# A change to a kernel

A Trainium2 kernel in raw Bass. Each change is traced through the code before it is run; then its result is given, and at the end why.

## The inputs

From the reference program:

~~~python
D_MODEL = 1024
BATCH = 1
SEQ = 1024
DEPTH = 2
POOL_WIDTH = 512
POOL_WINDOWS = (2, 4, 8, 16)
POOL_GROUP = POOL_WIDTH // len(POOL_WINDOWS)
CONV_WIDTH = 512
CONV_K = 3
AB_IN = 2 * POOL_WIDTH + 4 * CONV_WIDTH
AB_MIX = POOL_WIDTH + CONV_WIDTH
MLA_HEADS = 16
QK_NOPE = 64
QK_ROPE = 32
V_HEAD = 64
Q_LORA = 768
KV_LORA = 256
QK_HEAD = QK_NOPE + QK_ROPE
MLA_WIDTH = MLA_HEADS * V_HEAD
C_IN = Q_LORA + KV_LORA + QK_ROPE + MLA_WIDTH
ROPE_THETA = 10000.0
Q_BLOCK = 128
EPS = 1e-6
N_EVEN = (DEPTH + 1) // 2
N_ODD = DEPTH // 2
kernel_name = "hybrid_pool_shortconv_mla_trunk"
_drawn_inputs = setup_inputs
def setup_inputs(seed: int = 0) -> dict:
    key = jax.random.key(seed)
    ks = jax.random.split(key, 17)
    nrm = jax.random.normal
    f32 = jnp.float32
    x = nrm(ks[0], (BATCH, SEQ, D_MODEL), f32)
    offset = jax.random.randint(ks[1], (BATCH, 1), 0, 1024, dtype=jnp.int32)
    positions = (offset + jnp.arange(SEQ, dtype=jnp.int32)[None, :]).astype(jnp.int32)
    return {
        "x": x,
        "positions": positions,
        "norm_ab": 1.0 + 0.02 * nrm(ks[2], (N_EVEN, D_MODEL), f32),
        "w_in_ab": nrm(ks[3], (N_EVEN, D_MODEL, AB_IN), f32) * D_MODEL ** -0.5,
        "pool_w": nrm(ks[4], (N_EVEN, len(POOL_WINDOWS), POOL_GROUP, POOL_GROUP), f32) * POOL_GROUP ** -0.5,
        "pool_scale": 1.0 + 0.1 * nrm(ks[5], (N_EVEN, POOL_WIDTH), f32),
        "conv_w": nrm(ks[6], (N_EVEN, CONV_K, CONV_WIDTH), f32) * CONV_K ** -0.5,
        "w_out_ab": nrm(ks[7], (N_EVEN, AB_MIX, D_MODEL), f32) * AB_MIX ** -0.5,
        "norm_c": 1.0 + 0.02 * nrm(ks[8], (N_ODD, D_MODEL), f32),
        "w_in_c": nrm(ks[9], (N_ODD, D_MODEL, C_IN), f32) * D_MODEL ** -0.5,
        "q_lat_norm": 1.0 + 0.02 * nrm(ks[10], (N_ODD, Q_LORA), f32),
        "w_uq": nrm(ks[11], (N_ODD, Q_LORA, MLA_HEADS * QK_HEAD), f32) * Q_LORA ** -0.5,
        "kv_lat_norm": 1.0 + 0.02 * nrm(ks[12], (N_ODD, KV_LORA), f32),
        "w_ukv": nrm(ks[13], (N_ODD, KV_LORA, MLA_HEADS * (QK_NOPE + V_HEAD)), f32) * KV_LORA ** -0.5,
        "q_head_norm": 1.0 + 0.02 * nrm(ks[14], (N_ODD, QK_HEAD), f32),
        "k_head_norm": 1.0 + 0.02 * nrm(ks[15], (N_ODD, QK_HEAD), f32),
        "w_out_c": nrm(ks[16], (N_ODD, MLA_WIDTH, D_MODEL), f32) * MLA_WIDTH ** -0.5,
    }
def setup_inputs(seed=0):
    import zlib
    import numpy as np
    out = dict(_drawn_inputs(seed))
    spreads = {}
    factors = {'norm_ab': 3.122,
     'norm_c': 8.0,
     'q_lat_norm': 8.0,
     'kv_lat_norm': 8.0,
     'q_head_norm': 8.0,
     'k_head_norm': 8.0}
    for name, (base, spread) in spreads.items():
        noise = np.random.default_rng([zlib.crc32(name.encode()), seed]).standard_normal(out[name].shape)
        drawn = base * np.exp(spread * noise) if base else spread * noise
        out[name] = __import__('jax').numpy.asarray(drawn.astype(out[name].dtype))
    for name, factor in factors.items():
        out[name] = (out[name] * factor).astype(out[name].dtype)
    return out
~~~

## The kernel

This version passes the check below. Parts that the changes do not touch are left out, as marked.

~~~python
from contextlib import ExitStack
import concourse.bass as bass
import numpy as np
from concourse import mybir
F32 = mybir.dt.float32
F32R = mybir.dt.float32r
I32 = mybir.dt.int32
F16 = mybir.dt.float16
ACT = mybir.ActivationFunctionType
ALU = mybir.AluOpType
AX_X = mybir.AxisListType.X
P = 128
BANK = 512
S = 1024
D = 1024
NT = S // P
NK = D // P
WINDOWS = (2, 4, 8, 16)
GROUPS = len(WINDOWS)
MIX = 512
AB_IN = 6 * MIX
CONV_K = 3
HEADS, NOPE, ROPE, VH = 16, 64, 32, 64
QKH = NOPE + ROPE
HALF = ROPE // 2
Q_LORA, KV_LORA = 768, 256
KQ, KKV = Q_LORA // P, KV_LORA // P
# ... lines 28 to 37 left out
BLK = 2 * P
# ... lines 39 to 43 left out
KVG, QG = HPG * (NOPE + VH), HPG * QKH
GROUP_W = KKV * KVG + KQ * QG
def f32(ap):
    return ap.bitcast(F32)
def by_tile(dram):
    return dram.rearrange("(t p) c -> p t c", p=P)
class Chain:
    def __init__(self, eng, sem, base=0):
        self.eng, self.sem, self.base, self.n = eng, sem, base, 0
    def __call__(self, ins):
        self.n += 1
        ins.then_inc(self.sem, 1)
        self.eng.wait_ge(self.sem, self.base + self.n)
# ... lines 57 to 60 left out
        link(nc.vector.tensor_tensor(t, y, y, ALU.mult))
        link(nc.vector.scalar_tensor_tensor(t, t, -0.5, x, ALU.mult, ALU.mult))
        link(nc.vector.scalar_tensor_tensor(y, t, 1.5, y, ALU.add, ALU.mult))
def three_passes(nc, out, w_hi, w_lo, a_hi, a_lo, first, last):
    nc.tensor.matmul(out, w_hi, a_hi, start=first, stop=False)
    nc.tensor.matmul(out, w_hi, a_lo, start=False, stop=False)
    return nc.tensor.matmul(out, w_lo, a_hi, start=False, stop=last)
def phase(nc, name):
    ctx = ExitStack()
    def sb(n, shape, dt=F32):
        return ctx.enter_context(nc.sbuf_tensor(f"{name}_{n}", shape, dt))
    def ps(n, shape):
        return ctx.enter_context(nc.psum_tensor(f"{name}_{n}", shape, F32))
# ... lines 74 to 80 stand in the diff
        w_at = nc.sbuf_base
        w = sb("w", [P, FIRST, NK, P])
        w_lo = nc.alloc_sbuf_tensor_at("mix_w_lo", [P, FIRST, NK, P], F32R, offset=w_at)
        w_hi = sb("w_hi", [P, FIRST, NK, P], F32R)
        pw = sb("pw", [P, GROUPS, P])
        pw_hi = sb("pw_hi", [P, P], F32R)
        pw_lo = sb("pw_lo", [P, P], F32R)
        scl = sb("scl", [P, GROUPS])
        cw = sb("cw", [P, CONV_K, GROUPS])
        u = sb("u", [P, S])
        za = sb("za", [P, S])
        hb = sb("hb", [P, S])
        bb = sb("bb", [P, S])
# ... lines 94 to 97 left out
        d_lo_at = nc.sbuf_base
        d_lo = sb("d_lo", [P, S], F32R)
        ones = nc.alloc_sbuf_tensor_at("mix_ones", [P, P], F32, offset=d_lo_at)
        rstd_all = sb("rstd_all", [P, S])
        count = sb("count", [P, max(WINDOWS)])
        inv = sb("inv", [P, max(WINDOWS)])
        head = sb("head", [P, max(WINDOWS)])
        gam = sb("gam", [P, NK])
        ms = sb("ms", [P, NT])
        rstd = sb("rstd", [P, NT])
        tmp = sb("tmp", [P, NT])
        x_sb = y
        proj = ps("proj", [P, FIRST, S])
        pooled = ps("pooled", [P, S])
        w_loaded = [sem(f"w_loaded{n}") for n in range(FIRST)]
        filled, shaped, gamma_in = sem("filled"), sem("shaped"), sem("gamma_in")
        x_in = [sem(f"x_in{k}") for k in range(NK)]
        x_high, x_done = sem("x_high"), sem("x_done")
        act_squared, pool_squared, added = sem("act_squared"), sem("pool_squared"), sem("added")
        summed, spread_ready, spread, rstd_set = sem("summed"), sem("spread_ready"), sem("spread"), sem("rstd_set")
        small = [sem(f"small{n}") for n in range(3)]
        hi_done, lo_done, proj_ready, evacuated = sem("hi_done"), sem("lo_done"), sem("proj_ready"), sem("evacuated")
        silued = sem("silued")
        counted, d_ready, pool_ready, mixed = sem("counted"), sem("d_ready"), sem("pool_ready"), sem("mixed")
        chain, pw_high, pw_done = sem("chain"), sem("pw_high"), sem("pw_done")
        N = 6 * GROUPS
# ... lines 124 to 129 stand in the diff
            @block.sync
            def _(sp):
                def load_x(k):
                    sp.dma_start(x_sb[:, k, :], x_t[k * P:(k + 1) * P, :]).then_inc(x_in[k], 16)
                def load(m, j, col):
# ... lines 135 to 141 stand in the diff
                load_x(1)
                first(2)
# ... lines 144 to 155 stand in the diff
                pool.wait_ge(filled, 3)
                nc.gpsimd.affine_select(out=ident[:], in_=ident[:], compare_op=ALU.not_equal, fill=1.0,
                                        base=0, pattern=[[-1, P]], channel_multiplier=1).then_inc(shaped, 1)
                tri = mask[:, S - P:S]
                nc.gpsimd.affine_select(out=tri, in_=tri, compare_op=ALU.is_ge, fill=MASKED,
                                        base=0, pattern=[[-1, P]], channel_multiplier=1)
                nc.gpsimd.iota(count[:], pattern=[[1, max(WINDOWS)]], base=1, channel_multiplier=0,
                               allow_small_or_imprecise_dtypes=True).then_inc(counted, 1)
                for k in range(ACT_SQ, NK):
                    pool.wait_ge(x_in[k], 16)
                    if k >= 6:
                        pool.wait_ge(added, k - 5)
                    nc.gpsimd.tensor_tensor(square_of(k)[:], x_sb[:, k, :], x_sb[:, k, :], ALU.mult).then_inc(pool_squared, 1)
            @block.scalar
            def _(act):
                with nc.allow_non_contiguous_dma(reason="a few scalars per channel"):
                    act.dma_start(gam[:], gamma.rearrange("(k p) -> p k", p=P)).then_inc(gamma_in, 16)
# ... lines 173 to 180 stand in the diff
                        act.wait_ge(gamma_in, 16)
                    nc.scalar.activation(act_hi[:, k, :], x_sb[:, k, :], ACT.Copy, scale=gam[:, k:k + 1]).then_inc(x_high, 1)
                def square(k):
                    nc.scalar.activation(square_of(k)[:], x_sb[:, k, :], ACT.Square).then_inc(act_squared, 1)
                for k in range(NK):
                    x_split(k)
                    if k < FIRST:
# ... lines 188 to 193 stand in the diff
                    act.dma_start(cw[:], conv_w.rearrange("k (g p) -> p k g", p=P)).then_inc(small[2], 16)
                act.wait_ge(spread, 1)
                nc.scalar.activation(rstd_all[:], pooled[:], ACT.Copy).then_inc(rstd_set, 1)
                act.wait_ge(small[0], 16)
                for m in range(N):
                    if m % 6 == 0:
                        if m:
# ... lines 201 to 208 stand in the diff
            @block.vector
            def _(dve):
                nc.vector.memset(ident[:], 0.0).then_inc(filled, 1)
                nc.vector.memset(mask[:], 0.0).then_inc(filled, 1)
# ... lines 213 to 219 stand in the diff
                    nc.vector.scalar_tensor_tensor(act_lo[:, k, :], x_sb[:, k, :], gam[:, k:k + 1], f32(act_hi[:, k, :]),
                                                   ALU.mult, ALU.subtract).then_inc(x_done, 1)
                def add_square(k):
                    total = sums[:, 0]
                    if k < ACT_SQ:
                        dve.wait_ge(act_squared, k + 1)
                    else:
                        dve.wait_ge(pool_squared, k - ACT_SQ + 1)
                    if k > 1:
                        dve.wait_ge(added, k - 1)
                    nc.vector.tensor_tensor(total, square_of(0)[:] if k == 1 else total, square_of(k)[:],
                                            ALU.add).then_inc(added, 1)
                dve.wait_ge(gamma_in, 16)
                for k in range(NK):
                    x_low(k)
                    if k < FIRST:
                        low(k)
# ... lines 237 to 242 stand in the diff
                diagonal = sums[:, 1].rearrange("p (t c) -> p t c", t=NT)
                dve.wait_ge(shaped, 1)
                nc.vector.tensor_tensor(diagonal, ident[:].unsqueeze(1).to_broadcast([P, NT, P]),
                                        rstd[:].unsqueeze(2).to_broadcast([P, NT, P]), ALU.mult).then_inc(spread_ready, 1)
                dve.wait_ge(counted, 1)
                dve.wait_ge(small[1], 16)
                dve.wait_ge(small[2], 16)
                dve.wait_ge(rstd_set, 1)
                def pool_sums(g, m):
                    win = WINDOWS[g]
                    src, n = u, 0
                    step = 1
                    while step < win:
                        dst = sums[:, n % 2]
# ... lines 257 to 263 stand in the diff
                    other = sums[:, n % 2]
                    link(nc.vector.scalar_tensor_tensor(other[:, win:], src[:, win:], 1.0 / win, u[:, win:],
                                                        ALU.mult, ALU.subtract))
                    link(nc.vector.tensor_tensor(other[:, :win], head[:, :win], u[:, :win], ALU.subtract))
                    link(nc.vector.tensor_copy(d_hi[:], other))
                    nc.vector.tensor_tensor(d_lo[:], other, f32(d_hi[:]), ALU.subtract).then_inc(d_ready, 1)
                def conv(g):
                    ch, acc = sums[:, 0], sums[:, 1]
                    dve.wait_ge(d_ready, g + 1)
                    link(nc.vector.tensor_tensor(ch, cb[:], hb[:], ALU.mult))
                    link(nc.vector.tensor_scalar(acc, ch, cw[:, 2, g:g + 1], None, ALU.mult))
                    for k in (1, 0):
                        lag = CONV_K - 1 - k
                        link(nc.vector.scalar_tensor_tensor(acc[:, lag:], ch[:, :S - lag], cw[:, k, g:g + 1],
# ... lines 278 to 284 stand in the diff
                    nc.vector.tensor_tensor(dest[m % 6][:], proj[:, m % FIRST], rstd_all[:], ALU.mult).then_inc(evacuated, 1)
                    if m % 6 == 1:
                        dve.wait_ge(evacuated, m + 1)
                        dve.wait_ge(pw_high, g + 1)
                        nc.vector.tensor_tensor(pw_lo[:], pw[:, g], f32(pw_hi[:]), ALU.subtract).then_inc(pw_done, 1)
                        pool_sums(g, m + 2)
                    if m % 6 == 4:
                        dve.wait_ge(evacuated, m + 1)
                        conv(g)
                        dve.wait_ge(pool_ready, g + 1)
                        dve.wait_ge(silued, 2 * g + 1)
                        nc.vector.scalar_tensor_tensor(y[:, g, :], pooled[:], scl[:, g:g + 1], za[:],
                                                       ALU.mult, ALU.mult).then_inc(mixed, 1)
                    if m % 6 == 5:
                        dve.wait_ge(silued, 2 * g + 2)
# ... lines 300 to 308 stand in the diff
                        m = 6 * g + j
                        pe.wait_ge(lo_done, m + 1)
# ... lines 311 to 317 stand in the diff
                def pool_map(g):
                    pe.wait_ge(pw_done, g + 1)
                    pe.wait_ge(d_ready, g + 1)
                    if not isinstance(g, int):
                        pe.wait_ge(mixed, g)
                    for c in range(2):
                        cols = slice(c * BANK, (c + 1) * BANK)
                        last = three_passes(nc, pooled[:, cols], pw_hi[:], pw_lo[:],
                                            d_hi[:, cols], d_lo[:, cols], True, True)
                    last.then_inc(pool_ready, 1)
                def token_sums():
                    pe.wait_ge(added, NK - 1)
                    for t in range(NT):
                        last = nc.tensor.matmul(pooled[:, t:t + 1], sums[:, 0, t * P:(t + 1) * P], ones[:, 0:1],
                                                start=True, stop=True)
                    last.then_inc(summed, 1)
                def spread_rstd():
                    pe.wait_ge(spread_ready, 1)
                    for c in range(2):
                        cols = slice(c * BANK, (c + 1) * BANK)
                        last = nc.tensor.matmul(pooled[:, cols], ones[:], sums[:, 1, cols], start=True, stop=True)
                    last.then_inc(spread, 1)
                for k in range(NK):
                    pe.wait_ge(x_done, k + 1)
                    for j in range(FIRST):
                        if k == 0:
                            pe.wait_ge(lo_done, j + 1)
                        for c in range(2):
                            last = project(j, k, c)
                        if k == NK - 1:
                            last.then_inc(proj_ready, 1)
# ... lines 349 to 352 left out
                project_group(0, FIRST)
                with pe.Fori(1, GROUPS) as g:
                    project_group(g, 0)
class Weights:
    def __init__(self, nc, keep, name):
        self.nc = nc
        self.w = keep.enter_context(nc.sbuf_tensor(f"{name}_w", [P, 2, NK, P], F32))
        self.w_hi = keep.enter_context(nc.sbuf_tensor(f"{name}_w_hi", [P, 2, NK, P], F32R))
        self.w_lo = keep.enter_context(nc.sbuf_tensor(f"{name}_w_lo", [P, 2, NK, P], F32R))
        self.w_loaded = [keep.enter_context(nc.semaphore(f"{name}_w_loaded{n}")) for n in range(2)]
        self.hi_done = keep.enter_context(nc.semaphore(f"{name}_hi_done"))
        self.lo_done = keep.enter_context(nc.semaphore(f"{name}_lo_done"))
    def load(self, sp, w_in, m, slot, col):
        sp.wait_ge(self.lo_done, m + 1)
        sp.dma_start(self.w[:, slot], w_in.rearrange("(k p) n -> p k n", p=P)[:, :, col]).then_inc(
            self.w_loaded[slot], 16)
    def high(self, act, m, proj_ready=None):
        act.wait_ge(self.w_loaded[m % 2], 16 * (m // 2 + 1))
        if proj_ready is not None:
            act.wait_ge(proj_ready, m + 1)
        self.nc.scalar.activation(self.w_hi[:, m % 2], self.w[:, m % 2], ACT.Copy).then_inc(self.hi_done, 1)
    def low(self, dve, m):
        dve.wait_ge(self.hi_done, m + 1)
        self.nc.vector.tensor_tensor(self.w_lo[:, m % 2], self.w[:, m % 2], f32(self.w_hi[:, m % 2]),
                                     ALU.subtract).then_inc(self.lo_done, 1)
def output_projection(nc, name, features, res_dram, dest, w, w_hi, w_lo, w_in, norm=None, following=None):
    ctx, sb, ps, sem = phase(nc, name)
    with ctx:
# ... lines 381 to 389 left out
        if norm:
            gamma, ident, act_hi, act_lo = norm
            gam = sb("gamma", [P, D])
# ... lines 393 to 402 left out
        with nc.Block() as block:
            @block.sync
            def _(sp):
                def load(t):
                    n = t % SLOTS
                    sp.dma_start(res[:, n, :], res_dram[t * P:(t + 1) * P, :]).then_inc(res_in[n], 16)
                for t in range(SLOTS):
                    load(t)
                if following:
                    for m in range(2):
                        following[1].load(sp, following[0], m, m, slice(m * P, (m + 1) * P))
                for t in range(NT):
# ... lines 415 to 417 left out
                    if t and t - 1 + SLOTS < NT:
# ... lines 419 to 422 left out
                        load(before + SLOTS)
# ... lines 424 to 426 left out
            def _(act):
                if norm:
                    act.dma_start(gam[:], gamma.to_broadcast([P, D])).then_inc(gamma_in, 16)
                def split_features(t, ks=slice(0, NK)):
                    if t >= 2:
                        act.wait_ge(projected, t - 1)
                    nc.scalar.activation(a_hi[:, t % 2, ks], features[:, ks, t * P:(t + 1) * P],
                                         ACT.Copy).then_inc(a_high, 1)
                split_features(0, slice(0, NK // 2))
                for k in range(NK):
                    if k == 1:
                        split_features(0, slice(NK // 2, NK))
                    act.wait_ge(w_in, 16 * NK)
                    nc.scalar.activation(w_hi[:, k, :], w[:, k, :], ACT.Copy).then_inc(w_high, 1)
                split_features(1)
                for t in range(NT):
# ... lines 443 to 450 left out
                    if norm:
                        act.wait_ge(turned, t + 1)
                        nc.scalar.activation(act_hi[:, :, t * P:(t + 1) * P], tp[:], ACT.Copy).then_inc(act_high, 1)
                    if following and t in (2, 3):
                        following[1].high(act, t - 2)
            @block.vector
            def _(dve):
# ... lines 458 to 460 left out
                def low_features(t, half=1):
                    ks = slice(0, NK) if t else slice(half * NK // 2, (half + 1) * NK // 2)
                    dve.wait_ge(a_high, t + half + 1)
                    nc.vector.tensor_tensor(a_lo[:, t % 2, ks], features[:, ks, t * P:(t + 1) * P],
                                            f32(a_hi[:, t % 2, ks]), ALU.subtract).then_inc(a_done, 1)
                low_features(0, 0)
                for k in range(NK):
# ... lines 468 to 470 left out
                    nc.vector.tensor_tensor(w_lo[:, k, :], w[:, k, :], f32(w_hi[:, k, :]),
# ... lines 472 to 476 left out
                for t in range(NT):
# ... lines 478 to 481 left out
                    if norm:
                        one = slice(t, t + 1)
# ... lines 484 to 490 left out
                    if norm:
                        dve.wait_ge(act_high, t + 1)
                        cols = slice(t * P, (t + 1) * P)
                        nc.vector.tensor_tensor(act_lo[:, :, cols], tp[:], f32(act_hi[:, :, cols]),
                                                ALU.subtract).then_inc(act_done, 1)
                    if following and t in (2, 3):
                        following[1].low(dve, t - 2)
            @block.tensor
            def _(pe):
                def transpose(t):
# ... lines 501 to 503 left out
                    for k in range(NK):
                        last = nc.tensor.transpose(tp[:, k], xn[:, k * P:(k + 1) * P], ident[:])
                    last.then_inc(turned, 1)
                for t in range(NT):
                    pe.wait_ge(a_done, t + 2 if t else 1)
                    pe.wait_ge(added, t + 1)
                    for k in range(NK):
# ... lines 511 to 516 left out
                        for c in range(2):
                            cols = slice(c * BANK, (c + 1) * BANK)
                            last = three_passes(nc, out[:, t % 2, cols], a_hi[:, t % 2, k], a_lo[:, t % 2, k],
                                                w_hi[:, k, cols], w_lo[:, k, cols], k == 0, k == NK - 1)
                    last.then_inc(projected, 1)
                if following:
                    early, ps_next = following[1], following[2]
                    pe.wait_ge(act_done, NT // 2)
                    for m in range(2):
                        pe.wait_ge(early.lo_done, m + 3)
                        pe.wait_ge(added, NT + 1 + m)
                        for k in range(NK):
                            if m and k == 3:
                                transpose(NT - 1)
                            three_passes(nc, ps_next[:, m, :BANK], early.w_hi[:, m, k], early.w_lo[:, m, k],
                                         act_hi[:, k, :BANK], act_lo[:, k, :BANK], k == 0, k == NK - 1)
def latent_projection(nc, w_in, positions, q_lat_g, kv_lat_g, q_head_g, k_head_g, ident, act_hi, act_lo,
                      latent, gate, rms_qkv, q_tab, k_rope, k_rope_ss, gain, score_scale, rms_v, v_unscale, weights,
                      proj, w_ukv, w_uq, w_next, w_next_in):
    ctx, sb, ps, sem = phase(nc, "lat")
    with ctx:
        w_hi, w_lo, lo_done = weights.w_hi, weights.w_lo, weights.lo_done
# ... lines 539 to 569 left out
        proj_ready, evacuated = sem("proj_ready"), sem("evacuated")
# ... lines 571 to 575 left out
        LAT = KQ + KKV
        N = LAT + 1 + NK
        TOP_AT, SPREAD_AT = 2 * NT + P, 2 * NT + 2 * P
        with nc.Block() as block:
            @block.sync
            def _(sp):
                with sp.Fori(1, LAT // 2) as i:
                    for e in range(2):
                        weights.load(sp, w_in, 2 * i + e, e, bass.ds(sp.snap(i * 2 * P + e * P), P))
                for k in range(KKV):
                    sp.dma_start(w_next[0][:, k, :], w_ukv[k * P:(k + 1) * P, :KVG]).then_inc(w_next_in, 16)
                for k in range(KQ):
                    sp.dma_start(w_next[1][:, k, :], w_uq[k * P:(k + 1) * P, :QG]).then_inc(w_next_in, 16)
                weights.load(sp, w_in, LAT, 0, slice(LAT * P, LAT * P + P))
                with sp.Fori(0, NK // 2) as i:
                    for e in range(2):
                        weights.load(sp, w_in, 2 * i + LAT + 1 + e, 1 - e, bass.ds(sp.snap(i * 2 * P + Z_COL + e * P), P))
# ... lines 593 to 606 left out
            def _(act):
# ... lines 608 to 616 left out
                for m in range(N):
                    if 1 <= m < N - 1:
                        weights.high(act, m + 1, proj_ready)
                    act.wait_ge(proj_ready, m + 3)
                    src = proj[:, m % 2]
# ... lines 622 to 627 left out
                    if m < LAT:
                        nc.scalar.activation(latent[:, m, :], src, ACT.Copy, scale=gam[:, m:m + 1])
# ... lines 630 to 642 left out
                    elif m == LAT:
                        nc.scalar.activation(krt[0:ROPE, :], src[0:ROPE, :], ACT.Copy).then_inc(evacuated, 1)
# ... lines 645 to 647 left out
            def _(dve):
# ... lines 649 to 656 left out
                for which, quarter in ((0, 0.0), (1, 0.25)):
                    r = red[:, which]
# ... lines 659 to 663 left out
                    if which:
# ... lines 665 to 667 left out
                    weights.low(dve, 2 + which)
# ... lines 669 to 680 left out
                for which, tab in ((0, q_tab), (1, ktab)):
                    g1, g2 = head_g[:, which, NOPE:NOPE + HALF], head_g[:, which, NOPE + HALF:]
                    for n, (g, f) in enumerate(((g1, cos), (g2, sin), (g1, sin), (g2, cos))):
                        link(nc.vector.tensor_tensor(tab[:, n], f, by_token(g), ALU.mult))
                for m in range(4, LAT + 6):
                    weights.low(dve, m)
# ... lines 687 to 705 left out
                for m in range(LAT + 6, N):
                    weights.low(dve, m)
# ... lines 708 to 717 left out
                nc.vector.tensor_tensor(top_diag[0:VGROUPS, :], ident[0:VGROUPS, 0:VGROUPS],
# ... lines 719 to 726 left out
            def _(pe):
                def tile(m, slot, chunks=range(2)):
                    pe.wait_ge(lo_done, m + 3)
                    pe.wait_ge(evacuated, m + 1)
                    for c in chunks:
                        for k in range(NK):
                            cols = slice(c * BANK, (c + 1) * BANK)
                            last = three_passes(nc, proj[:, slot, cols], w_hi[:, slot, k], w_lo[:, slot, k],
                                                act_hi[:, k, cols], act_lo[:, k, cols], k == 0, k == NK - 1)
                    last.then_inc(proj_ready, 1)
                pe.sem_inc(proj_ready, 2)
# ... lines 738 to 751 left out
                for t in range(NT):
                    last = nc.tensor.transpose(turned_ps[:, t], krt[0:ROPE, t * P:(t + 1) * P],
                                               ident[0:ROPE, 0:ROPE])
                last.then_inc(small_ready, 1)
# ... lines 756 to 758 left out
                tile(N - 2, 1)
                pe.wait_ge(peaked, 1)
                nc.tensor.transpose(small_ps[0:VGROUPS, TOP_AT - P:TOP_AT], w_top[:], ident[:]).then_inc(peak_turned, 1)
                tile(N - 1, 0)
# ... lines 763 to 777 left out
def heads_and_attention(nc, w_ukv, w_uq, w_raw, w_place, w_in, latent, lat_lo, rms_qkv, rms_v, q_tab, k_rope, k_rope_ss,
                        gain, qk_d, v_d, score_scale, v_unscale, ident, mask, gate, w_out, w_next, w_next_in):
    ctx, sb, ps, sem = phase(nc, "heads")
    with ctx:
# ... lines 782 to 785 left out
        AHEAD, BEHIND, TURN_LAG, PIECES = 2, 2, 5, 6
# ... lines 787 to 814 left out
        def at(name, shape, dt, offset):
            return nc.alloc_sbuf_tensor_at(f"heads_{name}", shape, dt, offset=offset)
        half = KKV * KVG * 4
        kv_hi = [at("kv_hi0", [P, KKV, KVG], F32R, w_hi_at), kv_hi1]
        uq_hi = [at("uq_hi0", [P, KQ, QG], F32R, w_hi_at + half), uq_hi1]
        kv_raw, uq_raw = [w_raw[0], kv_raw1], [w_raw[1], uq_raw1]
        kv_lo = [at("kv_lo0", [P, KKV, KVG], F32R, w_place), at("kv_lo1", [P, KKV, KVG], F32R, kv_at1)]
        uq_lo = [at("uq_lo0", [P, KQ, QG], F32R, w_place + half), at("uq_lo1", [P, KQ, QG], F32R, uq_at1)]
        HALF_T = 2 * S * 2
        k_t = [at("k_t0", [P, 2, S], F16, w_hi_at), at("k_t1", [P, 2, S], F16, w_hi_at + 2 * HALF_T)]
        q_t = [at("q_t0", [P, 2, S], F16, w_hi_at + HALF_T), at("q_t1", [P, 2, S], F16, w_place)]
        v_st = at("v_st", [P, NT, 2 * VH], F32, w_place + HALF_T)
        probs_small = at("probs_small", [P, 2, BANK], F32, w_place + HALF_T + NT * 2 * VH * 4)
        pt_hi = at("pt_hi", [P, PIECES, BANK], F16, lat_hi_at)
        pt_lo = at("pt_lo", [P, PIECES, BANK], F16, lat_hi_at + PIECES * BANK * 2)
        o_at = lat_hi_at + PIECES * BANK * 4
        o_raw = at("o_raw", [P, 2, 4, 2 * VH], F32, o_at)
        o_sum = at("o_sum", [P, 2, 4, VH], F32, o_at + 16 * VH * 4)
        o_pair = at("o_pair", [P, 2, NT, 2 * VH], F32, o_at + 24 * VH * 4)
        probs_big = [probs_big0, at("probs_big1", [P, S], F32, o_at + 56 * VH * 4)]
# ... lines 835 to 869 left out
        def weight(tiles_kv, tiles_uq, g, chunk):
            name, k = chunk
            return (tiles_kv if name == "kv" else tiles_uq)[g % 2][:, k, :]
# ... lines 873 to 880 left out
        def roots(u, which):
            b, j = divmod(u, QUAD)
            return rs[:, b % 2, j, which].unsqueeze(2)
# ... lines 884 to 893 left out
        N = HEADS * NT
# ... lines 895 to 905 left out
        for n in range(N + BEHIND + TURN_LAG + 1):
            if n < N:
# ... lines 908 to 922 left out
        def scores(i, lo, hi):
            return (s_big if i >= 4 else s_small)[:, lo:hi]
        def probs(n, lo, hi):
            big = tile_of(n)[1] >= 4
            return probs_big[n // 2 % 2][:, lo:hi] if big else probs_small[:, n // 2 % 2, lo:hi]
# ... lines 928 to 935 left out
        with nc.Block() as block:
            @block.sync
            def _(sp):
# ... lines 939 to 960 left out
                def load_qk(h):
                    e, first = h % 2, slice(h * BLK, (h + 1) * BLK)
                    sp.dma_start_transpose(k_t[e][:], qk_d[:, 1, first]).then_inc(qk_in[e], 16)
                    sp.dma_start_transpose(q_t[e][:], qk_d[:, 0, first]).then_inc(qk_in[e], 16)
# ... lines 965 to 987 left out
                for k in range(NK):
                    sp.dma_start(w_next[:, k, :], w_out[k * P:(k + 1) * P, :]).then_inc(w_next_in, 16)
# ... lines 990 to 1000 left out
            def _(act):
                def weight_high(g, chunk):
                    if g:
                        act.wait_ge(w_landed, 16 * NCH * g)
                    else:
                        act.wait_ge(w_in, 16 * NCH)
                    nc.scalar.activation(weight(kv_hi, uq_hi, g, chunk), weight(kv_raw, uq_raw, g, chunk),
                                         ACT.Copy).then_inc(w_high, 1)
                def kv_split(c):
                    nc.scalar.activation(kv_features(lat_hi, c), kv_features(latent, c), ACT.Copy).then_inc(akv_high, 1)
                def q_split(t):
                    nc.scalar.activation(q_features(lat_hi, t), q_features(latent, t), ACT.Copy).then_inc(aq_high, 1)
                def head_split(w):
# ... lines 1014 to 1018 left out
                    nc.scalar.activation(y[:, w % 2, :, :, :QKH], x[:, w % XSLOTS], ACT.Copy).then_inc(y_high, 1)
# ... lines 1020 to 1025 left out
                def high(n, k):
                    width = len(pieces(tile_of(n)[1])[k]) * P
                    q = piece_no(n, k)
                    act.wait_ge(pt_ready, q + 1)
                    if q >= PIECES:
                        act.wait_ge(pv_done, q - PIECES + 1)
                    nc.scalar.activation(pt_hi[:, q % PIECES, :width], t_ps[:, banks[("piece", n, k)] % 3, :width],
                                         ACT.Copy).then_inc(pt_high, 1)
                def copy_out(g):
# ... lines 1035 to 1037 left out
                    nc.scalar.activation(o_raw[:, g % 2], o_ps[:, g % 2], ACT.Copy,
# ... lines 1039 to 1045 left out
                for u in range(UNITS):
# ... lines 1047 to 1054 left out
                    nc.scalar.activation(v[:, u % VSLOTS], kv_view(u)[:, :, NOPE:], ACT.Copy,
# ... lines 1056 to 1058 left out
                    nc.scalar.activation(x[:, u % XSLOTS, 1, :, :NOPE], kv_view(u)[:, :, :NOPE], ACT.Copy, scale=rms_kv)
# ... lines 1060 to 1068 left out
                    nc.scalar.activation(x[:, u % XSLOTS, 0], q_view(u), ACT.Copy, scale=rms_q)
# ... lines 1070 to 1075 left out
                for n in range(N + BEHIND):
                    if n < N:
                        for k in range(len(pieces(tile_of(n)[1]))):
                            high(n, k)
                    if n + AHEAD < N:
# ... lines 1081 to 1087 left out
            def _(dve):
                link = Chain(dve, chain)
                def weight_low(g, chunk):
                    dve.wait_ge(w_high, NCH * g + chunks.index(chunk) + 1)
                    nc.vector.tensor_tensor(weight(kv_lo, uq_lo, g, chunk), weight(kv_raw, uq_raw, g, chunk),
                                            f32(weight(kv_hi, uq_hi, g, chunk)), ALU.subtract).then_inc(w_done, 1)
# ... lines 1094 to 1119 left out
                def maxima(n):
# ... lines 1121 to 1125 left out
                    nc.vector.tensor_tensor_reduce(probs(n, 0, width), scores(i, 0, width), mask[:, S - width:],
                                                   score_scale[:], 3e38, ALU.add, ALU.min,
                                                   neg_max[:, h % 2, i:i + 1]).then_inc(s_free, 1)
                def low(n, k):
                    width = len(pieces(tile_of(n)[1])[k]) * P
                    q = piece_no(n, k)
                    dve.wait_ge(pt_high, q + 1)
                    nc.vector.tensor_tensor(pt_lo[:, q % PIECES, :width], t_ps[:, banks[("piece", n, k)] % 3, :width],
                                            pt_hi[:, q % PIECES, :width], ALU.subtract).then_inc(pt_low, 1)
# ... lines 1135 to 1177 left out
                for n in range(N + BEHIND + TURN_LAG + 1):
                    if n + AHEAD < N:
                        maxima(n + AHEAD)
                    if n < N:
                        for k in range(len(pieces(tile_of(n)[1]))):
                            low(n, k)
# ... lines 1184 to 1258 left out
            def _(pe):
                def score_tile(n):
# ... lines 1261 to 1266 left out
                    qs = slice(i * P, (i + 1) * P)
                    for kc in range(i // 4 + 1):
                        ks = slice(kc * BANK, min((kc + 1) * BANK, (i + 1) * P))
                        last = three_passes(nc, scores(i, ks.start, ks.stop), q_t[e][0:QKH, 0, qs],
                                            q_t[e][0:QKH, 1, qs], k_t[e][0:QKH, 0, ks], k_t[e][0:QKH, 1, ks],
                                            True, True)
                    last.then_inc(s_ready, 1)
                def transposes(n, k):
# ... lines 1275 to 1280 left out
                    for r, j in enumerate(pieces(tile_of(n)[1])[k]):
                        last = nc.tensor.transpose(t_ps[:, b, r * P:(r + 1) * P], probs(n, j * P, (j + 1) * P), ident[:])
                    last.then_inc(pt_ready, 1)
                def product(n, k):
# ... lines 1285 to 1296 left out
                    for r, j in enumerate(pieces(i)[k]):
                        blk = slice(r * P, (r + 1) * P)
                        nc.tensor.matmul(out, pt_hi[:, q % PIECES, blk], v2[e][:, j, :], start=(j == 0), stop=False)
                        last = nc.tensor.matmul(out[:, :VH], pt_lo[:, q % PIECES, blk], v2[e][:, j, :VH],
                                                start=False, stop=(j == i))
                    last.then_inc(pv_done, 1)
                def turn(pair, c):
                    b = bank_free(pe, ("turn", pair, c))
                    pe.wait_ge(o_scaled, 4 * pair + 4)
                    for r in range(4):
                        last = nc.tensor.transpose(t_ps[:, b, r * P:(r + 1) * P], o_pair[:, pair % 2, 4 * c + r, :], ident[:])
                    last.then_inc(o_turned, 1)
                for u in range(UNITS):
                    g, t = divmod(u, NT)
                    tokens = slice(t * P, (t + 1) * P)
# ... lines 1312 to 1318 left out
                    for k in range(KKV):
                        if t == 0:
                            pe.wait_ge(w_done, NCH * g + k + 1)
                        last = three_passes(nc, kv_ps[:, u % 2], lat_hi[:, KQ + k, tokens], lat_lo[:, KQ + k, tokens],
                                            kv_hi[g % 2][:, k, :], kv_lo[g % 2][:, k, :], k == 0, k == KKV - 1)
                    last.then_inc(kv_ready, 1)
# ... lines 1325 to 1328 left out
                    for k in range(KQ):
                        if t == 0:
                            pe.wait_ge(w_done, NCH * g + KKV + k + 1)
                        last = three_passes(nc, q_ps[:, u % 2, :QG], lat_hi[:, k, tokens], lat_lo[:, k, tokens],
                                            uq_hi[g % 2][:, k, :], uq_lo[g % 2][:, k, :], k == 0, k == KQ - 1)
                    last.then_inc(q_ready, 1)
                for n in range(N + BEHIND + TURN_LAG + 1):
                    if n + AHEAD < N:
                        score_tile(n + AHEAD)
                    old = n - BEHIND
                    new_pieces = len(pieces(tile_of(n)[1])) if n < N else 0
                    old_pieces = len(pieces(tile_of(old)[1])) if 0 <= old < N else 0
# ... lines 1341 to 1349 left out
def hybrid_trunk(nc, x, x_t, positions, norm_ab, w_in_ab, pool_w, pool_scale, conv_w, w_out_ab, norm_c, w_in_c,
# ... lines 1351 to 1354 left out
    with ExitStack() as keep:
        def sb(n, shape, dt=F32, ctx=keep):
            return ctx.enter_context(nc.sbuf_tensor(n, shape, dt))
        ident = sb("ident", [P, P])
        mask = sb("mask", [P, S])
# ... lines 1360 to 1366 left out
        q_tab = sb("q_tab", [P, 4, NT, HALF])
        BIG = NK * S * 4
        base = -(-nc.sbuf_base // 32) * 32
        sb("arena01", [P, 2, NK, S])
        w_out0_in = keep.enter_context(nc.semaphore("w_out0_in"))
        w_out1_in = keep.enter_context(nc.semaphore("w_out1_in"))
        def big(n, name, dt=F32):
            return nc.alloc_sbuf_tensor_at(name, [P, NK, S], dt, offset=base + n * BIG)
        w_kv_in = keep.enter_context(nc.semaphore("w_kv_in"))
        with ExitStack() as layers:
            sb("arena23", [P, 2, NK, S], F32, layers)
            w_out0, w_out0_lo = big(0, "w_out0"), big(0, "w_out0_lo", F32R)
# ... lines 1379 to 1385 stand in the diff
                              w_out0_in, (norm_c, ident, act1_hi, act1_lo), (w_in_c[0], lat_weights, lat_ps))
            latent, gate = big(1, "latent"), big(0, "gate")
            w_place = -(-nc.sbuf_base // 32) * 32
            sb("w_place", [P, w_place - nc.sbuf_base + GROUP_W * 4], mybir.dt.uint8, layers)
            w_raw = (nc.alloc_sbuf_tensor_at("kv_raw0", [P, KKV, KVG], F32, offset=w_place),
                     nc.alloc_sbuf_tensor_at("uq_raw0", [P, KQ, QG], F32, offset=w_place + KKV * KVG * 4))
            latent_projection(nc, w_in_c[0], positions[0], q_lat_norm[0], kv_lat_norm[0], q_head_norm,
                              k_head_norm, ident, act1_hi, act1_lo, latent, gate, rms_qkv, q_tab, k_rope,
                              k_rope_ss, gain, score_scale, rms_v, v_unscale, lat_weights, lat_ps, w_ukv[0], w_uq[0], w_raw, w_kv_in)
        w_out1 = big(1, "w_out1")
        heads_and_attention(nc, w_ukv[0], w_uq[0], w_raw, w_place, w_kv_in, latent, big(1, "lat_lo", F32R), rms_qkv,
                            rms_v, q_tab, k_rope, k_rope_ss, gain, qk_d, v_d, score_scale, v_unscale, ident, mask,
                            gate, w_out_c[0], w_out1, w_out1_in)
        with nc.sbuf_tensor("w_out1_hi", [P, NK, D], F32R) as w_hi:
            output_projection(nc, "out1", gate, x1_d, out[0], w_out1, w_hi, big(1, "w_out1_lo", F32R), w_out1_in)
INPUTS = ["x", "x_t", "positions", "norm_ab", "w_in_ab", "pool_w", "pool_scale", "conv_w", "w_out_ab", "norm_c",
          "w_in_c", "q_lat_norm", "w_uq", "kv_lat_norm", "w_ukv", "q_head_norm", "k_head_norm", "w_out_c"]
def kernel(**inputs):
# ... lines 1404 to 1407 left out
    for name in INPUTS:
        a = np.ascontiguousarray(inputs["x"][0].T if name == "x_t" else inputs[name])
# ... lines 1410 to 1415 left out
~~~

## The check

Each version is built for the chip and then run in the instruction-level simulator with its race detector on. The run must end, and the outputs must be finite and agree with the reference within bounds. A version can fail by a data race, a semaphore race, a deadlock, NaN or inf, wrong values, a read of memory that it has not written, or a refusal by the build. The simulator fills memory that was never written with NaN and refuses most reads of bytes that still belong to an earlier tile.

## Change 1, to the kernel above

~~~diff
--- before.py
+++ after.py
@@ -74,7 +74,8 @@
     def sem(n):
         return ctx.enter_context(nc.semaphore(f"{name}_{n}"))
     return ctx, sb, ps, sem
-def mixers(nc, x_t, gamma, w_in, pool_w, pool_scale, conv_w, ident, mask, act_hi, act_lo, y, w_out, w_next, w_next_in):
+def mixers(nc, x_t, gamma, w_in, pool_w, pool_scale, conv_w, ident, mask, act_hi, act_lo, y, w_out, w_next, w_next_in,
+           early_w, early_hi, early_lo):
     ctx, sb, ps, sem = phase(nc, "mix")
     with ctx:
         FIRST = 3
@@ -124,6 +125,10 @@
         dest = [u, za, hb, bb, cb, zb]
         w_rows = w_in.rearrange("(k p) n -> p k n", p=P)
         ACT_SQ = NK // 2
+        def weight(m, which):
+            early = 3 <= m < 6
+            tile = ((early_w, early_hi, early_lo) if early else (w, w_hi, w_lo))[which]
+            return tile[:, m % FIRST]
         def square_of(k):
             return dest[k % 6]
         with nc.Block() as block:
@@ -135,7 +140,7 @@
                     sp.wait_ge(proj_ready, m + 1)
                     sp.dma_start(w[:, j % FIRST], w_rows[:, :, col]).then_inc(w_loaded[j % FIRST], 16)
                 def first(j):
-                    sp.dma_start(w[:, j], w_rows[:, :, j * MIX:j * MIX + P]).then_inc(w_loaded[j], 16)
+                    sp.dma_start(weight(j, 0), w_rows[:, :, j * MIX:j * MIX + P]).then_inc(w_loaded[j % FIRST], 16)
                 load_x(0)
                 first(0)
                 first(1)
@@ -144,12 +149,12 @@
                 for k in range(2, NK):
                     load_x(k)
                 for j in range(FIRST, 6):
-                    load(j, j, slice(j * MIX, j * MIX + P))
-                for k in range(NK):
-                    sp.dma_start(w_next[:, k, :], w_out[k * P:(k + 1) * P, :]).then_inc(w_next_in, 16)
+                    first(j)
                 with sp.Fori(1, GROUPS) as g:
                     for j in range(6):
                         load(6 * g + j, j, bass.ds(sp.snap(g * P + j * MIX), P))
+                for k in range(NK):
+                    sp.dma_start(w_next[:, k, :], w_out[k * P:(k + 1) * P, :]).then_inc(w_next_in, 16)
             @block.gpsimd
             def _(pool):
                 nc.gpsimd.memset(ones[:], 1.0).then_inc(filled, 1)
@@ -173,8 +178,9 @@
                 act.sem_inc(proj_ready, FIRST)
                 def high(m):
                     act.wait_ge(w_loaded[m % FIRST], 16 * (m // FIRST + 1))
-                    act.wait_ge(proj_ready, m + 1)
-                    nc.scalar.activation(w_hi[:, m % FIRST], w[:, m % FIRST], ACT.Copy).then_inc(hi_done, 1)
+                    if m >= 6:
+                        act.wait_ge(proj_ready, m + 1)
+                    nc.scalar.activation(weight(m, 1), weight(m, 0), ACT.Copy).then_inc(hi_done, 1)
                 def x_split(k):
                     act.wait_ge(x_in[k], 16)
                     if k == 0:
@@ -188,6 +194,7 @@
                         high(k)
                     if 1 <= k <= ACT_SQ:
                         square(k - 1)
+                high(FIRST)
                 act.dma_start(pw[:], pool_w.rearrange("g c d -> c g d")).then_inc(small[0], 16)
                 with nc.allow_non_contiguous_dma(reason="a few scalars per channel"):
                     act.dma_start(scl[:], pool_scale.rearrange("(g p) -> p g", p=P)).then_inc(small[1], 16)
@@ -201,8 +208,8 @@
                             act.wait_ge(pw_done, m // 6)
                             act.wait_ge(pool_ready, m // 6)
                         nc.scalar.activation(pw_hi[:], pw[:, m // 6], ACT.Copy).then_inc(pw_high, 1)
-                    if FIRST - 1 <= m < N - 1:
-                        high(m + 1)
+                    if FIRST - 1 <= m < N - 2:
+                        high(m + 2)
                     if m % 6 in (1, 5):
                         act.wait_ge(evacuated, m + 1)
                         nc.scalar.activation(dest[m % 6][:], dest[m % 6][:], ACT.Silu).then_inc(silued, 1)
@@ -213,7 +220,7 @@
                 link = Chain(dve, chain)
                 def low(m):
                     dve.wait_ge(hi_done, m + 1)
-                    nc.vector.tensor_tensor(w_lo[:, m % FIRST], w[:, m % FIRST], f32(w_hi[:, m % FIRST]),
+                    nc.vector.tensor_tensor(weight(m, 2), weight(m, 0), f32(weight(m, 1)),
                                             ALU.subtract).then_inc(lo_done, 1)
                 def x_low(k):
                     dve.wait_ge(x_high, k + 1)
@@ -237,6 +244,7 @@
                     if k >= 2:
                         add_square(k - 1)
                 add_square(NK - 1)
+                low(FIRST)
                 dve.wait_ge(summed, 1)
                 link(nc.vector.tensor_scalar(ms[:], pooled[:, :NT], 1.0 / D, EPS, ALU.mult, ALU.add))
                 rsqrt(nc, link, rstd[:], tmp[:], ms[:])
@@ -257,7 +265,8 @@
                         link(nc.vector.tensor_tensor(dst[:, step:], src[:, step:], src[:, :S - step], ALU.add))
                         link(nc.vector.tensor_copy(dst[:, :step], src[:, :step]))
                         src, n, step = dst, n + 1, 2 * step
-                    low(m)
+                    if g:
+                        low(m)
                     link(nc.vector.tensor_scalar(head[:, :win], count[:, :win], float(win), None, ALU.min))
                     link(nc.vector.reciprocal(inv[:, :win], head[:, :win]))
                     link(nc.vector.tensor_tensor(head[:, :win], src[:, :win], inv[:, :win], ALU.mult))
@@ -278,7 +287,7 @@
                                                             acc[:, lag:], ALU.mult, ALU.add))
                     link(nc.vector.tensor_tensor(acc, acc, bb[:], ALU.mult))
                 for m in range(N):
-                    if FIRST - 1 <= m < N - 1 and m % 6 != 2:
+                    if FIRST <= m < N - 1 and m % 6 != 2:
                         low(m + 1)
                     g = m // 6
                     dve.wait_ge(proj_ready, m + FIRST + 1)
@@ -300,9 +309,9 @@
                         nc.vector.tensor_tensor(y[:, GROUPS + g, :], sums[:, 1], zb[:], ALU.mult)
             @block.tensor
             def _(pe):
-                def project(slot, k, c):
+                def project(m, k, c):
                     cols = slice(c * BANK, (c + 1) * BANK)
-                    return three_passes(nc, proj[:, slot, cols], w_hi[:, slot, k], w_lo[:, slot, k],
+                    return three_passes(nc, proj[:, m % FIRST, cols], weight(m, 1)[:, k], weight(m, 2)[:, k],
                                         act_hi[:, k, cols], act_lo[:, k, cols], k == 0, k == NK - 1)
                 def project_group(g, j0):
                     for j in range(j0, 6):
@@ -311,7 +320,7 @@
                         pe.wait_ge(evacuated, m - FIRST + 1)
                         for c in range(2):
                             for k in range(NK):
-                                last = project(j % FIRST, k, c)
+                                last = project(j if isinstance(g, int) else 6 + j, k, c)
                         last.then_inc(proj_ready, 1)
                         if j == 4:
                             pool_map(g)
@@ -1379,7 +1388,9 @@
             features, act1_lo = big(2, "features"), big(2, "act1_lo", F32R)
             act1_hi = big(3, "act1_hi", F32R)
             mixers(nc, x_t, norm_ab[0], w_in_ab[0], pool_w[0], pool_scale[0], conv_w[0], ident, mask,
-                   big(1, "act0_hi", F32R), big(3, "act0_lo", F32R), features, w_out_ab[0], w_out0, w_out0_in)
+                   big(1, "act0_hi", F32R), big(3, "act0_lo", F32R), features, w_out_ab[0], w_out0, w_out0_in,
+                   *(nc.alloc_sbuf_tensor_at(f"early_{n}", [P, 3, NK, P], dt, offset=base + at * 3 * NK * P * 4)
+                     for n, dt, at in (("w", F32, 0), ("hi", F32R, 1), ("lo", F32R, 0))))
             lat_weights = Weights(nc, layers, "lat")
             lat_ps = layers.enter_context(nc.psum_tensor("lat_proj", [P, 2, S], F32))
             output_projection(nc, "out0", features, x[0], x1_d, w_out0, big(1, "w_out0_hi", F32R), w_out0_lo,
~~~

### Trace

1. Hunks in order.
 - `mixers` gains `early_w, early_hi, early_lo`.
 - `weight(m, which)` picks the early tiles for m = 3..5, else `w, w_hi, w_lo`, slot `m % 3`.
 - `first(j)` loads `weight(j, 0)` and increments `w_loaded[j % FIRST]`.
 - Loads 3, 4, 5 become `first(j)`, without the wait on `proj_ready`; the `w_next` loads move behind the `Fori`.
 - `high` waits on `proj_ready` only for m >= 6.
 - ScalarE gets `high(FIRST)` in the prelude, and the loop runs `high(m + 2)`.
 - `low` uses `weight`; `low(FIRST)` is added in the VectorE prelude; `pool_sums` skips `low` for g = 0; the loop starts its `low` at m = 3.
 - `project` takes m instead of the slot; `project_group` passes j or 6 + j.
 - The call allocates three tiles in the arena at `base`.

2. Space and aliasing of the early tiles. Each is 3*8*128*4 = 12288 bytes per partition. `early_w` and `early_lo` lie at `base`, `early_hi` at `base + 12288`, ending at 24576. `big(0)` is 32768 bytes, so they stay inside it. `act0_hi` is `big(1)`, features is `big(2)`, `act0_lo` is `big(3)`: no overlap. `early_lo` over `early_w` is the same in-place form as `w_lo` over `w`. The only other user of `big(0)` in this phase is `w_out0`.

3. Can the `w_out0` load overwrite an early tile that TensorE still reads? The last `load` has m = 6*3 + 5 = 23 and runs `sp.wait_ge(proj_ready, m + 1)`, so 24. The count starts at 3 by `act.sem_inc(proj_ready, FIRST)`, and tile m raises it to m + 4; 24 means that tile 20 has finished. Tiles 3 to 5 finished before it. VectorE's and ScalarE's accesses to the early tiles precede those matmuls through `lo_done`. The moved loads are safe because of that wait.

4. Loads in SP's order: `load_x(0)`, `first(0)`, `first(1)`, `load_x(1)`, `first(2)`, `load_x(2..7)`, then `first(3)`, `first(4)`, `first(5)`. The diff's context covers this whole stretch, and it has no wait. `first` itself is one `dma_start` with `.then_inc(w_loaded[j % FIRST], 16)`. Thus `first(0)` and `first(3)` both increment `w_loaded[0]`, `first(1)` and `first(4)` `w_loaded[1]`, `first(2)` and `first(5)` `w_loaded[2]`.
 Before the change, load 3 ran behind `sp.wait_ge(proj_ready, 4)`: tile 0 finished, which followed `high(0)`'s wait on 16. The two DMAs could not be in flight together.

5. Can `high(0)` be released by the wrong increments? It runs `act.wait_ge(w_loaded[m % FIRST], 16 * (m // FIRST + 1))`, so `w_loaded[0] >= 16`. The destinations differ (`w[:, 0]` and `early_w[:, 0]`), but the semaphore is shared. The Trainium skill's DMA page says that each DMA's engines complete independently, and that with two DMAs in flight on one semaphore a threshold can be passed by the later DMA's early completions before the earlier has fully landed. Issue order on SP gives no completion order across engines.
 So 16 may be, for example, 12 from `first(0)` and 4 from `first(3)`, and ScalarE would read `w[:, 0]` with partitions missing.

6. Does anything between them order it after all? SP never waits on `w_loaded` or on ScalarE before `first(3)`. The seven `load_x` transfers in between make the overlap less likely in time but are not a completion wait. `high(0)`'s only other former condition, `proj_ready >= 1`, was met by the initial increment of 3 and did not hold SP. The question stays open in the code: different increments can meet `high(0)`'s wait.

7. The later thresholds. `high(3)` waits 32, which is the full sum of `first(0)` and `first(3)`. Load 6 waits `proj_ready >= 7`, tile 3 finished, after `high(3)`; `high(6)` waits 48. From there each reuse is ordered again. The defect is confined to the first wait on `w_loaded[0]`.

8. Counts of `hi_done`: the prelude gives 0, 1, 2, 3; the loop with 2 <= m < 22 gives 4 to 23. All 24 in order. `lo_done`: prelude 0 to 3; m = 3 gives 4, m = 4 gives 5, up to m = 7 giving 8; m = 8 is skipped since 8 % 6 = 2, while `pool_sums(1, 9)` at m = 7 gives `low(9)`; m = 9 gives 10. The last, m = 22, gives 23. Group 0's `low(3)` is in the prelude and skipped by `if g`. No duplicate or gap.

9. Does the earlier `high` deadlock? At m = 5, `high(7)` needs `proj_ready >= 8`, tile 4; tile 4 needs `evacuated >= 2` and `lo_done >= 5`, both earlier VectorE work. At m = 7, `high(9)` needs tile 6, which needs `low(6)` (VectorE m = 5) and `evacuated >= 4`. VectorE at m = 7 waits for `hi_done >= 10` in `pool_sums`, and ScalarE issues `high(9)` before its Silu; both progress. At m = 11, `high(13)` needs tile 10, issued before `pool_map(1)`. At m = 12 ScalarE needs `pool_ready >= 2`, whose inputs come from m = 7 and pw. No cycle.

10. Slot reuse: `high(6)` overwrites `w_hi[:, 0]` after tile 3, and tile 0 was its last reader. In the TensorE loop `project(6 + j, ...)` gives slot j % 3 and non-early tiles. For g = 0, j = 3..5 reads the early tiles written by `high` and `low`. Operand dtypes are unchanged: F32R for the matmul operands. These close.

11. Weighing: values, counts, slots and space are consistent. The one fault is in steps 4 to 6: two unordered DMAs on `w_loaded[0]` while ScalarE waits for 16. It holds in the first instructions on every schedule as a missing ordering, and a detector of semaphore races should report it at `high(0)` or at the second load. The forecast is a semaphore race, ahead of any data race on `w[:, 0]` that it implies.

Verdict before the run: it fails with a semaphore race (chance of passing: 6 in 100).

### Result

The version failed with a semaphore race.

~~~text
SemaphoreRace: Activation (I-172) waits for semaphore $103 mix_w_loaded0 >= 16, which can be met by SP (I-65) (incremented it to 16) and also by SP (I-75) (incremented it to 32): on hardware the wait may pass after either.
~~~

## Trying a fix

Steps 4 and 5 found it: I-65 is likely `first(0)`, I-75 likely `first(3)`, I-172 the wait of `high(0)` on `mix_w_loaded0`. The repair can order `first(3)` to `first(5)` after the completion of loads 0 to 2; SP waits supply this with every threshold kept.

~~~diff
--- before.py
+++ after.py
@@ -150,4 +150,5 @@
                     load_x(k)
                 for j in range(FIRST, 6):
+                    sp.wait_ge(w_loaded[j % FIRST], 16)
                     first(j)
                 with sp.Fori(1, GROUPS) as g:
~~~

SP now issues each early load after the first load on its semaphore has brought the full 16. Its increments are ordered after those that `high(0)` to `high(2)` count, so these waits have one meaning. Counts and the 32 of `high(3)` stay. No deadlock arises, since loads 0 to 2 are already issued and wait for nothing. The remaining risk is a fault that the first message hid, such as in the shifted `high` order; steps 8 and 9 argue against it. Chance of passing: 90 in 100.

The patched version passed the check.

The run confirms, for the check only and not on a chip, that SP's three waits remove the race with every threshold kept. The patch cures the fault: each second load now starts only after the first has landed. It gives up the overlap of loads 3 to 5 with loads 0 to 2 on their semaphores. Separate semaphores for loads 3 to 5, with `high`'s thresholds recounted, would be another place to mend.

## Why change 1 failed

The deciding rule is in the message and in the Trainium skill's DMA page: two DMAs in flight on one semaphore can fill each other's count before either has fully landed. Before the change, load 3 stood behind `sp.wait_ge(proj_ready, m + 1)`, so tile 0 had finished, and with it the wait of `high(0)`. With that wait dropped, a chip could read an incomplete `w[:, 0]` (not run).

The trace in hindsight. Steps 4 to 6 decided it. One remark in step 4 is false: "The diff's context covers this whole stretch". `load_x(1)` and `first(2)` are printed only in the kernel listing, and they contain no wait, so the order stands. The counts recompute: `proj_ready` 24 means tile 20, `high(6)` waits 48, and `high` and `low` each cover 0 to 23 once. The patched version keeps the early tiles, the moved `w_out` loads and the earlier `high` order, so the conclusions of steps 2, 3 and 9 hold for the check. The patched version orders the second loads on `w_loaded[1]` and `w_loaded[2]` too.

To carry over. When a prefetch drops the wait in front of a DMA because its destination is new, check whether its completion semaphore is still shared with an earlier DMA that a lower threshold waits for. As long as a lower threshold waits for the earlier DMA alone, and the waiter does not already know that this DMA has landed, a new buffer with an old semaphore needs either an order after the earlier DMA's completion or a semaphore of its own; with a semaphore of its own, later thresholds must be recounted.
